# A change to a kernel

A Trainium2 kernel in raw Bass. Each change is traced through the code before it is run; then its result is given, and at the end why.

## The inputs

From the reference program:

~~~python
D_MODEL = 1024
BATCH = 1
SEQ = 512
DEPTH = 1
CHUNK = 64
A_HEADS = 8
A_HEAD_DIM = 64
A_WIDTH = A_HEADS * A_HEAD_DIM
A_LEFT_CHUNKS = 8
A_BAND = (A_LEFT_CHUNKS + 1) * CHUNK
REL_CLIP = 128
B_BLOCK = 128
B_GROUPS = 4
B_WIDTH = D_MODEL // 2
B_GROUP_DIM = B_WIDTH // B_GROUPS
C_WIDTH = D_MODEL // 2
C_BLOCKS = 8
C_BLOCK_DIM = C_WIDTH // C_BLOCKS
CONV_WIDTH = 4
LRU_C = 8.0
N_BRANCH = 3
IN_COLS = 3 * A_WIDTH + 2 * B_WIDTH + 2 * C_WIDTH + N_BRANCH * D_MODEL
N_GROUPS = 4
EXPERTS_PER_GROUP = 4
N_EXPERTS = N_GROUPS * EXPERTS_PER_GROUP
TOP_K = 2
D_EXPERT = D_MODEL // 2
EPS = 1e-6
kernel_name = 'hybrid_streaming_gated_trunk'
~~~

The reference program's inputs, by name, type and shape:

~~~text
x: float32 [1, 512, 1024]
norm1_g: float32 [1, 1024]
w_in: float32 [1, 1024, 6656]
b_gate: float32 [1, 3, 1024]
rel_bias: float32 [1, 8, 257]
sgu_norm_g: float32 [1, 512]
sgu_w: float32 [1, 4, 128, 128]
sgu_b: float32 [1, 4, 128]
conv_w: float32 [1, 4, 512]
conv_b: float32 [1, 512]
rg_wa: float32 [1, 8, 64, 64]
rg_ba: float32 [1, 512]
rg_wx: float32 [1, 8, 64, 64]
rg_bx: float32 [1, 512]
rg_lambda: float32 [1, 512]
w_branch: float32 [1, 3, 512, 1024]
w_out: float32 [1, 1024, 1024]
norm2_g: float32 [1, 1024]
router_grp_w: float32 [1, 1024, 4]
router_grp_b: float32 [1, 4]
router_exp_w: float32 [1, 1024, 16]
router_exp_b: float32 [1, 16]
exp_w_gate: float32 [1, 16, 1024, 512]
exp_w_up: float32 [1, 16, 1024, 512]
exp_w_down: float32 [1, 16, 512, 1024]
final_norm_g: float32 [1024]
~~~

## The kernel

This version passes the check below. Parts that the changes do not touch are left out, as marked.

~~~python
from collections import namedtuple
from contextlib import ExitStack
import concourse.bass as bass
from concourse import mybir
F32 = mybir.dt.float32
F32R = mybir.dt.float32r
BF16 = mybir.dt.bfloat16
I32 = mybir.dt.int32
ALU = mybir.AluOpType
ACT = mybir.ActivationFunctionType
AX = mybir.AxisListType
P = 128
TOK = 512
NT = TOK // P
D = 1024
KD = D // P
AW = 512
HEADS = 8
DH = AW // HEADS
CHUNK = 64
NPAIR = AW // P
CLIP = 128
LRU_C = 8.0
CONV = 4
NG = 4
EPG = 4
NE = NG * EPG
DE = D // 2
EPS = 1e-6
NEG = -1e30
Q0, K0, V0, U0, SV0, XG0, XR0, GL0 = (AW * i for i in range(8))
HI_SLOTS = 4
RAW_MIX = 4
AHEAD = 3
PER_PAIR = 5
PER_OUT = 9
B_SV = 0
B_V = 4
B_PAIR = 8
B_GATE = B_PAIR + PER_PAIR * NPAIR
B_OUT = B_GATE + PER_OUT * NPAIR
B_EXP = B_OUT + 8
PER_TILE = 12
PAIRED = 14
XR, KK, QQ, UU, XG = range(PER_PAIR)
BRANCH_ORDER = (2, 1, 0)
GROUPS = (((0, 3),), ((1, 3),), ((0, 1), (1, 1)), ((0, 2), (0, 0)), ((1, 2), (1, 0)))
TOGETHER = ((0, 1), (2,), (3, 4))
PER_ATT = len(GROUPS)
N_GROUPS = PER_ATT * NPAIR
LAST_STEP = N_GROUPS + 2
def parts(g):
    at, out = 0, []
    for h, i in GROUPS[g % PER_ATT]:
        out.append((h, i, at, P * (i + 1)))
        at += P * (i + 1)
    return out
PAR_LAM, PAR_CB, PAR_BA, PAR_BX, PAR_CW, PAR_GATE = (NPAIR * n for n in (0, 1, 2, 3, 4, 8))
N_PAR = PAR_GATE + 3 * KD
OVER = 7
MAX_TILES = NE + OVER
PER_EXPERT = TOK // P
SLOT_TILES = NE * PER_EXPERT + 1
ZERO_ROW = (SLOT_TILES - 1) * P
PLACED = (2, 3, 3)
BIG = 3.0e38
LO_DVE_0 = 32
LAST_BLOCKS = (((1, "g", 0, 0), (1, "g", 2, 0))
# ... lines 69 to 72 left out
def build(nc, a, out):
    slots = nc.dram_tensor("slots", [SLOT_TILES * P, D], F32, kind="Internal").ap()
    toep = nc.dram_tensor("toep", [HEADS, 3 * P], F32, kind="Internal").ap()
# ... lines 76 to 80 left out
    with ctx:
        def sem(name):
            return ctx.enter_context(nc.semaphore(name))
        def psum(name, shape, dt=F32):
            return ctx.enter_context(nc.psum_tensor(name, shape, dt))
        def sb(stack, name, shape, dt=F32):
            return stack.enter_context(nc.sbuf_tensor(name, shape, dt))
# ... lines 88 to 102 left out
        AREA_A, AREA_B = 30 * 256, 34 * 256
# ... lines 104 to 133 left out
        with ExitStack() as s2:
# ... lines 135 to 153 left out
            xT_lo = sb(s2, "xT_lo", [P, KD, P], F32R)
            hT_hi = sb(s2, "hT_hi", [P, DE // P, P], F32R)
            hT_lo = sb(s2, "hT_lo", [P, DE // P, P], F32R)
            silu = sb(s2, "silu", [P, DE])
# ... lines 158 to 162 left out
        def tile0_part(x, g):
            k = sum(PLACED[:g])
            return x[:, k:k + PLACED[g], :].rearrange("p k n -> p (k n)")
# ... lines 166 to 174 left out
        def score_home(g, h=0):
            return ps[:, (4, 5, 4 + h, 4, 5)[g % PER_ATT], :]
        def probsT_of(g):
            if g % 2 == 0:
                return probsT[:, :]
            return igate_decay[:, 0, :] if g // PER_ATT == NPAIR - 1 else macc[:, 1, :]
        def turned_x(t):
            return ps[:, 2 * t:2 * t + 2, :].rearrange("p a (b n) -> p (a b) n", n=P)
        def macc_of(k):
            return gate_buf[:, 3, :] if k % 2 == 0 else macc[:, 0, :]
        def probs_of(n):
            return probs_third[:, :] if n % 3 == 2 else probs[:, n % 3, :]
        one_hot = raw[:, 1, 0:NT * P]
        sel = first_lo[:, 0:NT, :]
        SUMS = ("acc0", "acc1", "acc2", "z0", "acc3", "z1", "second3", "z2", "z3")
        def summed(name):
            return SUMS.index(name) + 1
        def y_lo(t):
            return raw_mg[:, t, :]
        def y_hi(t):
            return raw_mg[:, 4 + t, :] if t < 3 else raw[:, 0, :]
        ps = psum("ps", [P, 8, 512])
        S = {n: sem(n) for n in (
# ... lines 198 to 208 left out
            "exp_in exp_done scattered tab "
            "x_even_in x_odd_in xT_ps xT_hi_done xT_done silu_done hid_done hT_ps hT_hi_done hT_done "
            "y_act y_even_stored y_odd_stored y_last_stored before_last_stored sel_ps sel_done z_ps "
            "y_sum y_sq y_stat y_rstd y_norm y_out dve_chain").split()}
        raw_in = [sem(f"raw_in{s}") for s in range(RAW_MIX)]
# ... lines 214 to 221 left out
        EVEN, ODD = (even_buf, even_in), (odd_buf, odd_in)
        def raw_buf(b):
            return raw[:, b % RAW_MIX, :] if b < B_EXP else even_buf[b - B_EXP]
        def landed(eng, b):
            if b < B_EXP:
                eng.wait_ge(raw_in[b % RAW_MIX], 16 * (b // RAW_MIX + 1))
            else:
                eng.wait_ge(even_in[b - B_EXP], 16)
        x_even, x_odd, y_even, y_odd = (xn2[:, n, :] for n in range(4))
        At = namedtuple("At", "i here here_count then then_count x x_in x_count y y_free y_count")
        def at_even(q):
            return At(2 * q, EVEN, 16 * q + 16, ODD, 16 * q + 16, x_odd, S["x_odd_in"], 16 * q + 16,
                      y_odd, S["y_odd_stored"], 16 * q)
        def at_odd(q):
            return At(2 * q + 1, ODD, 16 * q + 16, EVEN, 16 * q + 32, x_even, S["x_even_in"], 16 * q + 32,
                      y_even, S["y_even_stored"], 16 * q + 16)
        def at_last(n):
            count = 16 * (PAIRED // 2)
            return At(n + (PAIRED - 1), EVEN, n * 16 + count, EVEN, n * 16 + (count + 16),
                      x_even, S["x_even_in"], n * 16 + (count + 16), y_tile[:, :], S["y_last_stored"], n * 16)
        def loop_block(i, r):
            return i * PER_TILE + (B_EXP + 8 + r - PER_TILE)
        def place(at, r):
            (bufs, sems), count = (at.here, at.here_count) if r < PER_TILE else (at.then, at.then_count)
            return bufs[r % PER_TILE], sems[r % PER_TILE], count
        def lo_wait(eng, b):
            if b < B_EXP:
                eng.wait_ge(S["lo_pool"], b + 1)
            else:
                eng.wait_ge(S["lo_dve"], LO_DVE_0 + b - B_EXP + 1)
        def lo_wait_loop(eng, i, r):
            eng.wait_ge(S["lo_dve"], loop_block(i, r) - (B_EXP - 1 - LO_DVE_0))
        def split_hi(b):
            landed(nc.scalar, b)
            if b >= HI_SLOTS:
                nc.scalar.wait_ge(S["w_used"], b - HI_SLOTS + 1)
            nc.scalar.activation(w_hi[:, b % HI_SLOTS, :], raw_buf(b), ACT.Copy)\
                .then_inc(S["hi_act"], 1)
        def split_hi_loop(at, r):
            buf, landed_in, count = place(at, r)
            nc.scalar.wait_ge(landed_in, count)
            nc.scalar.wait_ge(S["w_used"], loop_block(at.i, r) - (HI_SLOTS - 1))
            nc.scalar.activation(w_hi[:, (8 + r) % HI_SLOTS, :], buf, ACT.Copy).then_inc(S["hi_act"], 1)
        def split_lo(eng, b):
            eng.wait_ge(S["hi_act"], b + 1)
            eng.tensor_tensor(w_lo[:, b % HI_SLOTS, :], raw_buf(b),
                              w_hi[:, b % HI_SLOTS, :].bitcast(F32), ALU.subtract)\
               .then_inc(S["lo_pool"] if b < B_EXP else S["lo_dve"], 1)
        def split_lo_loop(at, r):
            nc.vector.wait_ge(S["hi_act"], loop_block(at.i, r) + 1)
            nc.vector.tensor_tensor(w_lo[:, (8 + r) % HI_SLOTS, :], place(at, r)[0],
                              w_hi[:, (8 + r) % HI_SLOTS, :].bitcast(F32), ALU.subtract)\
               .then_inc(S["lo_dve"], 1)
        def pair_block(j, r):
            return B_PAIR + PER_PAIR * j + r
        def out_block(m, r):
            return B_GATE + PER_OUT * m + r
        def gate_steps(r):
            first = PER_ATT * (NPAIR - 1)
            return [first + r] if r < 6 else [first + 6, first + 7] if r == 6 else []
# ... lines 282 to 284 left out
            def rows2(w, k0, c0):
                return w[k0 * P:(k0 + 2) * P, c0:c0 + 512].rearrange("(k p) n -> p k n", p=P)
            def load(b, src, n_k):
                if b >= RAW_MIX:
                    lo_wait(sp, b - RAW_MIX)
                sp.dma_start(raw_buf(b).rearrange("p (k n) -> p k n", k=n_k), src).then_inc(raw_in[b % RAW_MIX], 16)
            def load_block(places, r, src):
                bufs, sems = places
                sp.dma_start(bufs[r].rearrange("p (k n) -> p k n", k=2), src).then_inc(sems[r], 16)
            def tile_source(e, before, r):
                if r < 4:
                    return rows2(w_g[e], 2 * r, 0)
                if r < 8:
                    return rows2(w_u[e], 2 * (r - 4), 0)
                return rows2(w_d[before], 2 * (r % 2), 512 * ((r - 8) // 2))
# ... lines 300 to 325 left out
            def cols(c0):
                return w_in[:, c0:c0 + P].rearrange("(k p) n -> p k n", p=P)
# ... lines 328 to 370 left out
            def load_rows(block, dst, landed_in, turned):
                sp.wait_ge(S["xT_ps"], turned)
                sp.dma_start(dst, slots[bass.ds(block * P, P), :]).then_inc(landed_in, 16)
            def rows_after(i, places):
                if places is EVEN:
                    load_rows((i + 1) * PER_EXPERT, x_odd, S["x_odd_in"], i)
                else:
                    load_rows((i + 1) * PER_EXPERT, x_even, S["x_even_in"], i)
# ... lines 379 to 484 left out
            def x2_power(t):
                pool.wait_ge(S["x2_stat"], t + 1)
                pool.tensor_tensor(stat[:, 5, t:t + 1], stat[:, 4, t:t + 1], minus_half[:, :], ALU.pow)\
                    .then_inc(S["x2_rstd"], 1)
# ... lines 489 to 502 left out
            def gather(k, dst, t):
                pool.indirect_dma_start(
                    dst, None, slots,
                    bass.IndirectOffsetOnAxis(ap=slot_idx[:, 2 * t + k:2 * t + k + 1], axis=0))\
                    .then_inc(got_in[k][t], 16)
# ... lines 508 to 519 left out
        def _(act):
            act.dma_start(g1_row[:, :], a["norm1_g"][0:1, :]).then_inc(S["g1_in"], 16)
            act.dma_start(probs[0:HEADS, 0, 0:2 * CLIP + 1], a["rel_bias"][0]).then_inc(S["relb_in"], 16)
            def x_square(t):
                act.wait_ge(x0_in[t], 16)
                if t > 0:
                    act.wait_ge(S["x0_sq_done"], t)
                act.activation(x0_sq[:, :], x0[:, t, :], ACT.Square, accum_out=stat[:, 0, t:t + 1])\
                   .then_inc(S["x0_sq_done"], 1)
            def x_hi(t):
                act.wait_ge(S["x0_turned"], t + 1)
                act.activation(xn_hi[:, :, t * P:(t + 1) * P], turned_x(t), ACT.Copy)\
                   .then_inc(S["xn_hi_done"], 1)
# ... lines 533 to 581 left out
            def attention(step):
                take_probsT(step - 3)
                exps(step - 1)
            def a_out_hi(jp):
                act.wait_ge(S["out_ps"], PER_ATT * (jp + 1))
                act.activation(br_hi[:, 0, jp, :], ps[:, 7, :], ACT.Copy).then_inc(S["a_hi"], 1)
            def take(b, dst, func):
                act.wait_ge(S["w_used"], b + 1)
                act.activation(dst, ps[:, b % 2, :], func).then_inc(S["taken"], 1)
            def c_hi(j):
                act.wait_ge(S["c_mid"], j + 1)
                act.activation(br_hi[:, 2, j, :], gx[:, :], ACT.Copy).then_inc(S["ch"], 1)
            def b_hi(j):
                act.wait_ge(S["b_mid"], j + 1)
                act.activation(br_hi[:, 1, j, :], gu[:, :], ACT.Copy).then_inc(S["bh"], 1)
# ... lines 597 to 660 left out
            def mg_hi_part(k):
                act.wait_ge(S["macc_done"], k + 1)
                act.activation(mg_hi[:, k, :], macc_of(k), ACT.Copy, scale=0.5).then_inc(S["mg_hi_done"], 1)
# ... lines 664 to 681 left out
                        for c in range(2):
                            mg_hi_part(2 * (m - 1) + c)
            for b in range(B_OUT + AHEAD, B_EXP):
                split_hi(b)
                if b == B_OUT + AHEAD:
                    for c in range(2):
                        mg_hi_part(KD - 2 + c)
            def x2_square(half, t):
                n = NT * half + t
                act.wait_ge(S["x2_done"], n + 1)
                if n > 0:
                    act.wait_ge(S["x2_sq"], n)
                act.activation(y_tile[:, 0:512], x_rows[:, t, 512 * half:512 * (half + 1)], ACT.Square,
                               accum_out=stat[:, 4 * half, t:t + 1]).then_inc(S["x2_sq"], 1)
            def take_turned(n):
                act.wait_ge(S["turned_ps"], n + 1)
                if n >= 4:
                    act.wait_ge(S["logits_ps"], n - 3)
                act.activation(quarters[:, n % 4, :], ps[:, 4, :], ACT.Copy).then_inc(S["turned_done"], 1)
            def x2_scale(t):
                act.wait_ge(S["x2_rstd"], t + 1)
                act.wait_ge(S["x2g_done"], NT + t + 1)
                act.activation(xn2[:, t, :], xn2[:, t, :], ACT.Copy, scale=stat[:, 5, t:t + 1])\
                   .then_inc(S["xn2_done"], 1)
            for t in range(NT):
                take_turned(t)
                x2_square(0, t)
            for t in range(NT):
                x2_square(1, t)
                if t == NT - 2:
                    split_hi(B_EXP)
                take_turned(NT + t)
                x2_scale(t)
                if t == NT - 2:
                    split_hi(B_EXP + 1)
                    split_hi(B_EXP + 2)
            def xT_hi_part(n, home=xT_hi):
                act.wait_ge(S["xT_ps"], n)
                act.activation(home[:, :, :].rearrange("p k n -> p (k n)"),
                               ps[:, 3:5, :].rearrange("p a n -> p (a n)"), ACT.Copy)\
                   .then_inc(S["xT_hi_done"], 1)
            def silu_part(used):
                act.wait_ge(S["w_used"], used)
                act.activation(silu[:, :], ps[:, 0, :], ACT.Silu).then_inc(S["silu_done"], 1)
            def hT_hi_part(n):
                act.wait_ge(S["hT_ps"], n)
                act.activation(hT_hi[:, :, :].rearrange("p k n -> p (k n)"), ps[:, 2, :], ACT.Copy)\
                   .then_inc(S["hT_hi_done"], 1)
            def y_part(used, at, block):
                n = at.i
                act.wait_ge(S["w_used"], used)
                act.wait_ge(at.y_free, at.y_count)
                act.activation(at.y, ps[:, 5:7, :].rearrange("p a n -> p (a n)"), ACT.Copy).then_inc(S["y_act"], 1)
                act.wait_ge(S["y_act"], n + 1)
                act.dma_start(slots[bass.ds(block * P, P), :], at.y).then_inc(at.y_free, 16)
            for name in ("y_even_stored", "y_odd_stored", "y_last_stored"):
                act.sem_inc(S[name], 16)
            act.sem_inc(S["y_act"], 1)
            split_hi(B_EXP + AHEAD)
            for g in range(3):
                act.wait_ge(S["xT0_ps"], g + 1)
                act.activation(tile0_part(xT_hi, g), ps[:, 5 + g, 0:P * PLACED[g]], ACT.Copy)\
                   .then_inc(S["xT0_hi_done"], 1)
                if g == 1:
                    act.wait_ge(S["exp_in"], 2)
                    act.activation(route[:, 4, 0:4 * NG], route[:, 3, 0:4 * NG], ACT.Exp)\
                       .then_inc(S["exp_done"], 1)
                    act.activation(route[:, 12, :], route[:, 10, :], ACT.Exp).then_inc(S["exp_done"], 1)
                    act.activation(att[:, 0, 0:1], minus_half[:, :], ACT.Silu)
            act.sem_inc(S["xT_hi_done"], 1)
            for r in range(1, 8):
                if r + AHEAD < 8:
                    split_hi(B_EXP + r + AHEAD)
                elif r + AHEAD == 8:
                    split_hi_loop(at_odd(0), 0)
                else:
                    split_hi_loop(at_odd(0), r + AHEAD - 8)
                if r == 4:
                    silu_part(B_EXP + 4)
                if r == 6:
                    xT_hi_part(2, first_hi)
            def tile(at, block=None, tile_index=None):
                i = at.i
                for r in range(PER_TILE):
                    split_hi_loop(at, r + AHEAD + 1)
                    if r == 3:
                        act.wait_ge(S["hid_done"], i)
                        silu_part(loop_block(i, 4))
                    if r == 4:
                        hT_hi_part(i)
                    if r == 6 and block is None:
                        block = block_of(tile_index)
                    if r == 8:
                        xT_hi_part(i + 2)
                y_part(loop_block(i, PER_TILE), at, block)
            def block_of(tile_index):
                return act.value_load(block_table[0:1, bass.ds(tile_index + 1, 1)], min_val=0,
                                      max_val=SLOT_TILES - 1)
            split_hi_loop(at_odd(0), AHEAD)
            tile(at_odd(0), 0)
            tile(at_even(1), PER_EXPERT)
            tile(at_odd(1), 2 * PER_EXPERT)
            act.wait_ge(S["tab"], 1)
            n_stop = act.value_load(tile_table[0:1, 0:1], min_val=NE - PAIRED, max_val=MAX_TILES - PAIRED)
            tiles = n_stop + PAIRED
            with act.Fori(2, PAIRED // 2) as q:
                tile(at_even(q), (2 * q - 1) * PER_EXPERT)
                tile(at_odd(q), 2 * q * PER_EXPERT)
            with act.Fori(1, n_stop) as n:
                tile(at_last(n), tile_index=n + (PAIRED - 2))
            def hT_hi_half(h):
                act.wait_ge(S["hT_ps"], tiles + h)
                act.activation(hT_hi[:, 2 * h:2 * h + 2, :].rearrange("p k n -> p (k n)"), ps[:, 2 + h, 0:2 * P], ACT.Copy)\
                   .then_inc(S["hT_hi_done"], 1)
            at = at_last(n_stop)
            hT_hi_part(at.i)
            for s in range(1, PER_TILE + 1):
                split_hi_loop(at, s + AHEAD)
                if s == 4:
                    act.wait_ge(S["sel_ps"], 1)
                    act.activation(sel.rearrange("p k n -> p (k n)"), ps[:, 4, :], ACT.Copy).then_inc(S["sel_done"], 1)
                if s == 6:
                    before_block = block_of(n_stop + (PAIRED - 2))
                    act.wait_ge(S["w_used"], loop_block(at.i, 6))
                    act.wait_ge(S["y_last_stored"], at.y_count)
                    act.activation(y_tile[:, :], ps[:, 5:7, :].rearrange("p a n -> p (a n)"), ACT.Copy)\
                       .then_inc(S["y_act"], 1)
                    act.wait_ge(S["y_act"], at.i + 1)
                    act.dma_start(slots[bass.ds(before_block * P, P), :], y_tile[:, :]).then_inc(S["before_last_stored"], 16)
                if s == 8:
                    act.wait_ge(S["hid_done"], at.i)
                    silu_part(loop_block(at.i, 8))
                if s == 10:
                    hT_hi_half(0)
            hT_hi_half(1)
            for c in range(2):
                act.wait_ge(S["w_used"], loop_block(tiles, 3 + c))
                act.activation(xT_hi[:, 4 * c:4 * c + 4, :].rearrange("p k n -> p (k n)"), ps[:, 5 + c, :], ACT.Copy)\
                   .then_inc(S["xT_hi_done"], 1)
            for t in range(NT):
                act.wait_ge(S["y_sum"], summed(f"z{t}"))
                if t > 0:
                    act.wait_ge(S["y_sq"], t)
                act.activation(xn2[:, 0, :], y_lo(t), ACT.Square, accum_out=stat[:, 6, t:t + 1])\
                   .then_inc(S["y_sq"], 1)
        @block.tensor
        def _(pe):
            def three(dst, hi_l, lo_l, hi_r, lo_r, start, stop):
                pe.matmul(dst, hi_l, hi_r, start=start, stop=False)
                pe.matmul(dst, hi_l, lo_r, start=False, stop=False)
                return pe.matmul(dst, lo_l, hi_r, start=False, stop=stop)
            def w(b, part):
                return (w_hi, w_lo)[part][:, b % HI_SLOTS, :]
            pe.wait_ge(S["ones_done"], 1)
            pe.wait_ge(S["g1_in"], 16)
            for n in range(2):
                mm = pe.matmul(ps[:, 6 + n, :], ones_row[:, :], g1_row[:, n * 512:(n + 1) * 512], start=True, stop=True)
            mm.then_inc(S["g1_spread"], 1)
            pe.wait_ge(S["ident_done"], 2)
            def turn_x0(t):
                pe.wait_ge(S["x0_norm"], NT if t == NT - 1 else t + 1)
                for k in range(KD):
                    mm = pe.transpose(ps[:, 2 * t + k // 4, (k % 4) * P:(k % 4 + 1) * P], x0[:, t, k * P:(k + 1) * P], ident[:, :])
                mm.then_inc(S["x0_turned"], 1)
            def rows_block(b, kp, lhs_hi, lhs_lo, bank):
                if b > 0:
                    lo_wait(pe, b)
                for t in range(NT):
                    if b == 0:
                        if t == 0:
                            turn_x0(0)
                            turn_x0(1)
                        elif t + 1 < NT:
                            turn_x0(t + 1)
                        if t == 0:
                            lo_wait(pe, b)
                        pe.wait_ge(S["xn_done"], t + 1)
                    for kk in range(2):
                        k = 2 * kp + kk
                        mm = three(ps[:, bank + t, :], lhs_hi[:, k, t * P:(t + 1) * P],
                                   lhs_lo[:, k, t * P:(t + 1) * P],
                                   w(b, 0)[:, kk * 512:(kk + 1) * 512], w(b, 1)[:, kk * 512:(kk + 1) * 512],
                                   k == 0, k == KD - 1)
                mm.then_inc(S["w_used"], 1)
            rows_block(B_SV, 0, xn_hi, xn_lo, 0)
            pe.wait_ge(S["chan_in"], 96)
            pe.transpose(ps[:, 6, 0:N_PAR], gx[0:N_PAR, 0:P], ident[0:N_PAR, 0:N_PAR])
            pe.wait_ge(S["sgu_raw"], 16)
            for g in range(4):
                mm = pe.transpose(ps[:, 7, g * P:(g + 1) * P], gu[:, g * P:(g + 1) * P], ident[:, :])
            mm.then_inc(S["sguT_ps"], 1)
            for kp in range(1, 4):
                rows_block(B_SV + kp, kp, xn_hi, xn_lo, 0)
            pe.wait_ge(S["sguT_done"], 1)
            for kp in range(4):
                rows_block(B_V + kp, kp, xn_hi, xn_lo, 4)
            def cols_piece(b, bank, ks):
                for k in ks:
                    mm = three(ps[:, bank, :], w(b, 0)[:, k * P:(k + 1) * P], w(b, 1)[:, k * P:(k + 1) * P],
                               xn_hi[:, k, :], xn_lo[:, k, :], k == 0, k == KD - 1)
                if ks[-1] == KD - 1:
                    mm.then_inc(S["w_used"], 1)
            def together(jp, which):
                rows = [[(PER_ATT * jp + n, i, at, w) for n in TOGETHER[which]
                         for hh, i, at, w in parts(n) if hh == h] for h in range(2)]
                return [(h, *x) for pair in zip(*rows) for h, x in enumerate(pair)]
            def key_pieces(jp, which):
                for (h0, *a), (h1, *b) in zip(together(jp, which)[0::2], together(jp, which)[1::2]):
                    w = a[-1]
                    piece = 2 * P if w > 2 * P else P
                    for k0 in range(0, w, piece):
                        for h, (g, i, at, _) in ((h0, a), (h1, b)):
                            yield h, g, i, at, k0, min(w, k0 + piece)
            def scores(step):
                jp, r = divmod(step, PER_ATT)
                which = [groups[0] for groups in TOGETHER].index(r) if r in (0, 2, 3) else None
                if which is None or not 0 <= jp < NPAIR:
                    return
                if r == 0:
                    pe.wait_ge(S["taken"], pair_block(jp, QQ) + 1)
                if step == 0:
                    pe.wait_ge(S["taken"], 8)
                else:
                    pe.wait_ge(S["biased"], step)
                for h, g, i, at, k0, k1 in key_pieces(jp, which):
                    rows, home = slice(h * DH, (h + 1) * DH), 0 if which == 1 else at
                    mm = pe.matmul(score_home(g, h)[:, home + k0:home + k1], qT[rows, jp % 2, i * P:(i + 1) * P],
                                   kT[rows, jp % 2, k0:k1], start=True, stop=True)
                mm.then_inc(S["scores_ps"], len(TOGETHER[which]))
            def turn_probs(g):
                if not 0 <= g < N_GROUPS:
# ... lines 913 to 937 left out
            def attention(step):
                times_v(step - 3)
                turn_probs(step - 2)
                scores(step)
# ... lines 942 to 1032 left out
            def totals():
                for u in range(NT):
                    mm = pe.matmul(ps[:, 2, 2 * NE:3 * NE], tri[:, 1, :], picked_bf[:, u, :],
                                   start=(u == 0), stop=(u == NT - 1))
                mm.then_inc(S["counts_ps"], 1)
# ... lines 1038 to 1056 left out
                    b = B_OUT + 4 + kp
                    if t == 0:
                        lo_wait(pe, b)
                    for kk in range(2):
                        k = 2 * kp + kk
                        mm = three(ps[:, t, :], mg_hi[:, k, t * P:(t + 1) * P], mg_lo[:, k, t * P:(t + 1) * P],
                                   w(b, 0)[:, kk * 512:(kk + 1) * 512], w(b, 1)[:, kk * 512:(kk + 1) * 512],
                                   k == 0, k == KD - 1)
                        if t == NT - 1 and kk == 1:
                            mm.then_inc(S["w_used"], 1)
                        elif k == KD - 1:
                            mm.then_inc(S["x2_ps"], 1)
                        for job, *which in beside.get((t, k), ()):
                            job(*which)
            counts(NT - 2)
            place0(0, 0)
            turn_half(1, NT - 1)
            place0(0, 1)
            half_logits(1, NT - 1)
            place0(0, 2)
            for g in range(3):
                place0(1, g)
            counts(NT - 1)
            place0(2, 0)
            place0(3, 0)
            for t in range(2, NT):
                place0(t, 1)
            def turn_x(rows, landed_in, count):
                pe.wait_ge(landed_in, count)
                for k in range(KD):
                    mm = pe.transpose(ps[:, 3 + k // 4, (k % 4) * P:(k % 4 + 1) * P],
                                      rows[:, k * P:(k + 1) * P], ident[:, :])
                mm.then_inc(S["xT_ps"], 1)
            def turn_h(n):
                pe.wait_ge(S["hid_done"], n)
                for k in range(DE // P):
                    mm = pe.transpose(ps[:, 2, k * P:(k + 1) * P], hid[:, k * P:(k + 1) * P], ident[:, :])
                mm.then_inc(S["hT_ps"], 1)
            def expert_block(slot, bank, k0, n_k, hi, lo):
                for kk in range(2):
                    k = k0 + kk
                    mm = three(ps[:, bank, :], hi[:, k, :], lo[:, k, :],
                               w_hi[:, slot, kk * 512:(kk + 1) * 512], w_lo[:, slot, kk * 512:(kk + 1) * 512],
                               k == 0, k == n_k - 1)
                mm.then_inc(S["w_used"], 1)
            for r in range(8):
                if r < 3:
                    pe.wait_ge(S["xT0_done"], r + 1)
                lo_wait(pe, B_EXP + r)
                expert_block(r % HI_SLOTS, r // 4, 2 * (r % 4), KD, xT_hi, xT_lo)
                if r == 0:
                    for t in range(2, NT):
                        place0(t, 2)
                    totals()
                    pe.sem_inc(S["xT_ps"], 1)
                if r == 5:
                    turn_x(x_odd, S["x_odd_in"], 16)
            def tile(at, hi=xT_hi, lo=xT_lo):
                i = at.i
                for r in range(PER_TILE):
                    if r == 0:
                        pe.wait_ge(S["xT_done"], i + 1)
                        pe.wait_ge(S["silu_done"], i)
                    if r == 4:
                        turn_h(i)
                    if r == 8:
                        turn_x(at.x, at.x_in, at.x_count)
                        pe.wait_ge(S["hT_done"], i)
                    lo_wait_loop(pe, i, r)
                    slot = (8 + r) % HI_SLOTS
                    if r < 8:
                        expert_block(slot, r // 4, 2 * (r % 4), KD, hi, lo)
                    else:
                        expert_block(slot, 5 + (r - 8) // 2, 2 * (r % 2), DE // P, hT_hi, hT_lo)
            tile(at_odd(0), first_hi, first_lo)
            tile(at_even(1))
            tile(at_odd(1))
            pe.wait_ge(S["tab"], 1)
            n_stop = pe.value_load(tile_table[0:1, 0:1], min_val=NE - PAIRED, max_val=MAX_TILES - PAIRED)
            tiles = n_stop + PAIRED
            with pe.Fori(2, PAIRED // 2) as q:
                tile(at_even(q))
                tile(at_odd(q))
            with pe.Fori(1, n_stop) as n:
                tile(at_last(n))
            def turn_h_half(h):
                pe.wait_ge(S["hid_done"], tiles + h)
                for k in range(2):
                    mm = pe.transpose(ps[:, 2 + h, k * P:(k + 1) * P], hid[:, (2 * h + k) * P:(2 * h + k + 1) * P],
                                      ident[:, :])
                mm.then_inc(S["hT_ps"], 1)
            def up_quarter(slot, bank, k0):
                for kk in range(4):
                    k = k0 + kk
                    mm = three(ps[:, bank, 0:256], xT_hi[:, k, :], xT_lo[:, k, :],
                               w_hi[:, slot, kk * 256:(kk + 1) * 256], w_lo[:, slot, kk * 256:(kk + 1) * 256],
                               k == 0, k == KD - 1)
                mm.then_inc(S["w_used"], 1)
            i = n_stop + (PAIRED - 1)
            pe.wait_ge(S["xT_done"], i + 1)
            pe.wait_ge(S["silu_done"], i)
            turn_h(i)
            pe.wait_ge(S["routed"], NT + 2)
            for t in range(NT):
                mm = pe.transpose(ps[:, 4, t * P:(t + 1) * P], one_hot[:, t * P:(t + 1) * P], ident[:, :])
            mm.then_inc(S["sel_ps"], 1)
            for s, (e, what, k0, c0) in enumerate(LAST_BLOCKS):
                lo_wait_loop(pe, i, s)
                slot = (8 + s) % HI_SLOTS
                if what == "g":
                    expert_block(slot, 0, k0, KD, xT_hi, xT_lo)
                elif what == "u":
                    up_quarter(slot, 1 if c0 == 0 else 7, k0)
                else:
                    if s == 2:
                        pe.wait_ge(S["hT_done"], i)
                    if s == PER_TILE:
                        pe.wait_ge(S["y_act"], tiles)
                        pe.wait_ge(S["hT_done"], tiles)
                    if s == PER_TILE + 2:
                        pe.wait_ge(S["hT_done"], tiles + 1)
                    expert_block(slot, 5 + c0 // 512, k0, DE // P, hT_hi, hT_lo)
                if s == 10:
                    turn_h_half(0)
                if s == PER_TILE:
                    turn_h_half(1)
            pe.wait_ge(S["sel_done"], 1)
            for t in range(NT):
                if t < NT - 1:
                    pe.wait_ge(got_in[1][t], 16)
                    for c in range(2):
                        if (t, c) == (2, 1):
                            pe.wait_ge(S["xT_done"], tiles + 1)
                        pe.matmul(ps[:, 2 * t + c, :], ident[:, :], y_hi(t)[:, 512 * c:512 * (c + 1)],
                                  start=True, stop=False)
                for c in range(2):
                    if t == 0:
                        pe.wait_ge(S["xT_done"], tiles + 1 + c)
                    for x in (xT_hi, xT_lo):
                        mm = pe.matmul(ps[:, 2 * t + c, :], sel[:, t, :],
                                       x[:, 4 * c:4 * c + 4, :].rearrange("p k n -> p (k n)"),
                                       start=(t == NT - 1 and x is xT_hi), stop=(x is xT_lo))
                mm.then_inc(S["z_ps"], 1)
        @block.vector
        def _(dve):
            chained = [0]
            def link(ins):
                chained[0] += 1
                ins.then_inc(S["dve_chain"], 1)
                dve.wait_ge(S["dve_chain"], chained[0])
            dve.sem_inc(S["lo_dve"], LO_DVE_0)
            dve.memset(ones_row[:, :], 1.0).then_inc(S["ones_done"], 1)
            dve.memset(wa_diag[:, :, :], 0.0).then_inc(S["consts_dve"], 1)
            dve.memset(wx_diag[:, :, :], 0.0).then_inc(S["consts_dve"], 1)
            dve.wait_ge(S["relb_in"], 16)
            dve.tensor_copy(probs[0:HEADS, 0, 2 * CLIP + 1:3 * P],
                            probs[0:HEADS, 0, 2 * CLIP:2 * CLIP + 1].to_broadcast([HEADS, P - 1]))\
               .then_inc(S["toep_filled"], 1)
            dve.wait_ge(S["g1_spread"], 1)
            g1_rows = ps[:, 6:8, :].rearrange("p a n -> p (a n)")
            def x_mean(t):
                dve.wait_ge(S["x0_sq_done"], t + 1)
                dve.tensor_scalar(stat[:, 0, t:t + 1], stat[:, 0, t:t + 1], 1.0 / D, EPS, ALU.mult, ALU.add)\
                   .then_inc(S["x0_stat"], 1)
            def x_lo(t):
                dve.wait_ge(S["xn_hi_done"], t + 1)
                dve.tensor_tensor(xn_lo[:, :, t * P:(t + 1) * P], turned_x(t),
                                  xn_hi[:, :, t * P:(t + 1) * P].bitcast(F32), ALU.subtract)\
                   .then_inc(S["xn_done"], 1)
            def x_normed(t):
                dve.wait_ge(S["x0_rstd"], t + 1)
                dve.scalar_tensor_tensor(out=x0[:, t, :], in0=x0[:, t, :], scalar=stat[:, 1, t:t + 1],
                                         in1=g1_rows, op0=ALU.mult, op1=ALU.mult)\
                   .then_inc(S["x0_norm"], 1)
            x_mean(0)
            x_normed(0)
            x_mean(1)
            x_normed(1)
            x_mean(2)
            x_lo(0)
            x_normed(2)
            x_mean(3)
            x_lo(1)
            x_normed(3)
            x_lo(2)
            x_lo(3)
            dve.wait_ge(S["sguT_ps"], 1)
            link(dve.tensor_copy(par[:, :], ps[:, 6, 0:N_PAR]))
            dve.tensor_copy(sgu_wT[:, :, :].rearrange("p g t -> p (g t)"), ps[:, 7, :])\
               .then_inc(S["sguT_done"], 1)
            lam = par[:, PAR_LAM:PAR_LAM + NPAIR]
            mag, e1, s1, s2, acc = (chan[:, n, :] for n in (0, 1, 4, 5, 6))
            link(dve.tensor_scalar(mag, lam, -1.0, None, ALU.mult))
            dve.tensor_tensor(mag, lam, mag, ALU.max).then_inc(S["sp_exp"], 1)
            dve.wait_ge(S["sp_exp"], 2)
            link(dve.tensor_scalar(s2, e1, 2.0, None, ALU.add))
            link(dve.reciprocal(s1, s2))
            link(dve.tensor_tensor(s1, s1, e1, ALU.mult))
            link(dve.tensor_tensor(s2, s1, s1, ALU.mult))
            terms = 9
            link(dve.tensor_scalar(acc, s2, 1.0 / (2 * terms + 1), 1.0 / (2 * terms - 1), ALU.mult, ALU.add))
            for n in range(terms - 2, -1, -1):
                link(dve.tensor_tensor(acc, acc, s2, ALU.mult))
                link(dve.tensor_scalar(acc, acc, 1.0 / (2 * n + 1), None, ALU.add))
            link(dve.tensor_tensor(acc, acc, s1, ALU.mult))
            link(dve.tensor_scalar(mag, lam, -1.0, 0.0, ALU.mult, ALU.max))
            link(dve.scalar_tensor_tensor(out=acc, in0=acc, scalar=2.0, in1=mag, op0=ALU.mult, op1=ALU.add))
            link(dve.tensor_scalar(chan[:, 3, :], acc, -LRU_C / 2, None, ALU.mult))
            dve.tensor_scalar(chan[:, 2, :], acc, LRU_C / 2, None, ALU.mult).then_inc(S["chan_done"], 1)
            link(dve.tensor_scalar(par[:, PAR_BA:PAR_BA + 2 * NPAIR], par[:, PAR_BA:PAR_BA + 2 * NPAIR], 0.5, None,
                                   ALU.mult))
            dve.tensor_scalar(par[:, PAR_GATE:N_PAR], par[:, PAR_GATE:N_PAR], 0.5, None, ALU.mult)\
               .then_inc(S["chan_done"], 1)
            dve.wait_ge(S["chan_done"], 2)
            link(dve.memset(xrT[:, 0:CONV - 1], 0.0))
            dve.wait_ge(S["sgu_in"], 32)
            for t in range(NT):
                dve.wait_ge(S["sv_sq"], t + 1)
                dve.tensor_scalar(stat[:, 2, t:t + 1], stat[:, 2, t:t + 1], 1.0 / AW, EPS, ALU.mult, ALU.add)\
                   .then_inc(S["sv_stat"], 1)
            for t in range(NT):
                dve.wait_ge(S["sv_rstd"], t + 1)
                dve.scalar_tensor_tensor(out=sv_rows[:, t, :], in0=sv_rows[:, t, :],
                                         scalar=stat[:, 3, t:t + 1], in1=sgu_g_sb[:, :],
                                         op0=ALU.mult, op1=ALU.mult).then_inc(S["sv_done"], 1)
            def bias_and_max(g):
                if not 0 <= g < N_GROUPS:
                    return
                jp, dst, sc = g // PER_ATT, probs_of(g), score_home(g)
                stats = att[:, g % 3, :]
                dve.wait_ge(S["scores_ps"], g + 1)
# ... lines 1288 to 1321 left out
            def attention(step):
                normalise(step - 2)
                bias_and_max(step - 1)
            def a_out_lo(jp):
                dve.wait_ge(S["a_hi"], jp + 1)
                dve.tensor_tensor(br_lo[:, 0, jp, :], ps[:, 7, :], br_hi[:, 0, jp, :].bitcast(F32),
                                  ALU.subtract).then_inc(S["a_ready"], 1)
# ... lines 1329 to 1352 left out
            def recurrence(j):
                dve.wait_ge(S["mult_done"], j + 1)
                link(dve.scalar_tensor_tensor(out=igate[:, :], in0=igate[:, :], scalar=0.5, in1=rgate[:, :],
                                              op0=ALU.mult, op1=ALU.mult))
                link(dve.tensor_tensor_scan(out=conv[:, :], data0=decay[:, :], data1=igate[:, :], initial=0.0,
                                            op0=ALU.mult, op1=ALU.add))
            def c_out(j):
                dve.wait_ge(S["taken"], pair_block(j, XG) + 1)
                dve.tensor_tensor(gx[:, :], gx[:, :], conv[:, :], ALU.mult).then_inc(S["c_mid"], 1)
# ... lines 1362 to 1419 left out
            def mg_lo_part(k):
                dve.wait_ge(S["mg_hi_done"], k + 1)
                dve.scalar_tensor_tensor(out=mg_lo[:, k, :], in0=macc_of(k), scalar=0.5,
                                         in1=mg_hi[:, k, :].bitcast(F32), op0=ALU.mult, op1=ALU.subtract)\
                   .then_inc(S["mg_done"], 1)
# ... lines 1425 to 1454 left out
            def spread(x, *shape):
                return x.unsqueeze(2).to_broadcast([P, *shape])
            def four(n):
                return route[:, 2, NT * n:NT * (n + 1)]
# ... lines 1459 to 1465 left out
            def x2_add(half, t):
                at = slice(512 * half, 512 * (half + 1))
                dve.tensor_tensor(x_rows[:, t, at], ps[:, t if half else 4 + t, :], x_rows[:, t, at], ALU.add)\
                   .then_inc(S["x2_done"], 1)
            def x2_weigh(half, t):
                at = slice(512 * half, 512 * (half + 1))
                dve.wait_ge(S["x2_done"], NT * half + t + 1)
                dve.tensor_tensor(xn2[:, t, at], x_rows[:, t, at], g2_rows[:, at], ALU.mult)\
                   .then_inc(S["x2g_done"], 1)
            def x2_mean(t):
                dve.wait_ge(S["x2_sq"], NT + t + 1)
                dve.scalar_tensor_tensor(out=stat[:, 4, t:t + 1], in0=stat[:, 4, t:t + 1], scalar=1.0 / D,
                                         in1=stat[:, 0, t:t + 1], op0=ALU.mult, op1=ALU.add)\
                   .then_inc(S["x2_stat"], 1)
# ... lines 1480 to 1518 left out
            def overflow_tiles(n, table, full):
                link(dve.tensor_tensor(weight, over, row(21 + n, NE, PER_EXPERT - 1), ALU.mult))
                link(dve.max(eight[:, 8 * n:8 * n + 8], weight.rearrange(flat)))
                dve.tensor_scalar(table[:, NE + 1:NE + 9], eight[:, 8 * n:8 * n + 8], -1.0,
                                  float(full), ALU.mult, ALU.add)
            def full_tables():
                overflow_tiles(1, tile_table, NE)
                dve.tensor_copy(block_table[:, 1:NE + 1], row(24, NE))
                dve.tensor_copy(tile_table[:, 1:NE + 1], row(23, NE)).then_inc(S["tab"], 1)
# ... lines 1528 to 1533 left out
            def last_tile_rows():
                for n in range(2):
                    link(dve.tensor_tensor(last_rows[:, n:n + 1], last_rows[:, n:n + 1], last_rows[:, 2:3], ALU.max))
                    dve.tensor_scalar(last_rows[:, n:n + 1], last_rows[:, n:n + 1], float(P), float(n * P),
                                      ALU.mult, ALU.add)
# ... lines 1539 to 1562 left out
            def choose_last():
                for t in range(NT):
                    last = dve.tensor_scalar(one_hot[:, t * P:(t + 1) * P], count_row[:, :], place_last[:, t:t + 1],
                                             None, ALU.is_equal)
                last.then_inc(S["routed"], 1)
            def shares_in():
                for n, (x, best, c, at) in enumerate(((logs[:, :, 0:NG], g_max, NG, 3),
                                                      (masked, e_max, NE, 10))):
                    dve.tensor_tensor(row(at, NT, c), x, spread(best, NT, c), ALU.subtract)\
                       .then_inc(S["exp_in"], 1)
# ... lines 1573 to 1581 left out
            def combine_weights():
                link(dve.tensor_tensor(total, w_first[:, 0, :], w_first[:, 1, :], ALU.add))
                link(dve.tensor_tensor(total, total, g_sum, ALU.mult))
                link(dve.reciprocal(total, total))
                for k in range(2):
                    link(dve.tensor_tensor(w_first[:, k, :], w_first[:, k, :], total, ALU.mult))
            x2_add(0, 0)
            dve.wait_ge(S["route_in"], 48)
            dve.tensor_tensor(router_w[:, :, :], router_w[:, :, :],
                              g2_col.unsqueeze(2).to_broadcast([P, KD, NG + NE]), ALU.mult)\
               .then_inc(S["consts_dve"], 1)
            for t in range(1, NT):
                x2_add(0, t)
            dve.memset(padded[:, :, NE:], BIG)
            link(dve.memset(rise[:, :, 0:1], -BIG))
            dve.wait_ge(S["g2_in"], 48)
            for t in range(NT):
                x2_weigh(0, t)
            dve.memset(start_bf[:, :], 1.0).then_inc(S["consts_dve"], 1)
            dve.wait_ge(S["consts_dve"], 4)
            dve.wait_ge(S["consts_pool"], 11)
            dve.tensor_copy(start_bf[0:1, :], route[0:1, 19, 0:NE]).then_inc(S["consts_dve"], 1)
            dve.wait_ge(S["x2_sq"], NT)
            link(dve.tensor_scalar(stat[:, 0, :], stat[:, 0, :], 1.0 / D, EPS, ALU.mult, ALU.add))
            for t in range(NT):
                if t < NT - 1:
                    dve.wait_ge(S["x2_ps"], t + 1)
                else:
                    dve.wait_ge(S["w_used"], B_EXP)
                x2_add(1, t)
                x2_weigh(1, t)
                x2_mean(t)
                if t == 0:
                    dve.wait_ge(S["logits_ps"], NT)
                    link(dve.tensor_copy(early, ps[:, 5, 0:NT * 32]))
                if t > 0:
                    send(t - 1)
                choose(t)
            send(NT - 1)
            def xT_lo_part(n, hi=xT_hi, lo=xT_lo):
                dve.wait_ge(S["xT_hi_done"], n)
                dve.tensor_tensor(lo[:, :, :].rearrange("p k n -> p (k n)"),
                                  ps[:, 3:5, :].rearrange("p a n -> p (a n)"),
                                  hi[:, :, :].rearrange("p k n -> p (k n)").bitcast(F32), ALU.subtract)\
                   .then_inc(S["xT_done"], 1)
            def hT_lo_part(n):
                dve.wait_ge(S["hT_hi_done"], n)
                dve.tensor_tensor(hT_lo[:, :, :].rearrange("p k n -> p (k n)"), ps[:, 2, :],
                                  hT_hi[:, :, :].rearrange("p k n -> p (k n)").bitcast(F32), ALU.subtract)\
                   .then_inc(S["hT_done"], 1)
            def hidden(used, n):
                dve.wait_ge(S["w_used"], used)
                dve.wait_ge(S["silu_done"], n)
                dve.tensor_tensor(hid[:, :], silu[:, :], ps[:, 1, :], ALU.mult).then_inc(S["hid_done"], 1)
            split_lo(dve, B_EXP)
            for g in range(3):
                if g > 0:
                    split_lo(dve, B_EXP + g)
                dve.wait_ge(S["xT0_hi_done"], g + 1)
                dve.tensor_tensor(tile0_part(xT_lo, g), ps[:, 5 + g, 0:P * PLACED[g]],
                                  tile0_part(xT_hi, g).bitcast(F32), ALU.subtract).then_inc(S["xT0_done"], 1)
                if g == 0:
                    shares_in()
            dve.sem_inc(S["xT_done"], 1)
            for r in range(3, 8):
                split_lo(dve, B_EXP + r)
            overflow_count()
            overflow_tiles(0, block_table, NE * PER_EXPERT)
            for r in range(AHEAD):
                split_lo_loop(at_odd(0), r)
                if r == 0:
                    xT_lo_part(2, first_hi, first_lo)
            hidden(B_EXP + 8, 1)
            def tile(at):
                i = at.i
                for r in range(PER_TILE):
                    split_lo_loop(at, r + AHEAD)
                    if r == 5:
                        hT_lo_part(i)
                    if r == 8:
                        dve.wait_ge(S["hT_ps"], i)
                        hidden(loop_block(i, 8), i + 1)
                    if r == 9:
                        xT_lo_part(i + 2)
            tile(at_odd(0))
            full_tables()
            last_tile()
            tile(at_even(1))
            last_tile_rows()
            gather_swaps()
            tile(at_odd(1))
            gather_order()
            tile(at_even(2))
            share_of(0)
            share_of(1)
            tile(at_odd(2))
            combine_weights()
            dve.wait_ge(S["tab"], 1)
            n_stop = dve.value_load(tile_table[0:1, 0:1], min_val=NE - PAIRED, max_val=MAX_TILES - PAIRED)
            tiles = n_stop + PAIRED
            with dve.Fori(3, PAIRED // 2) as q:
                tile(at_even(q))
                tile(at_odd(q))
            choose_last()
            with dve.Fori(1, n_stop) as n:
                tile(at_last(n))
            def hidden_half(h):
                at = slice(256 * h, 256 * (h + 1))
                dve.wait_ge(S["w_used"], loop_block(tiles, 2 * h - 2))
                dve.tensor_tensor(hid[:, at], silu[:, at], ps[:, 7 if h else 1, 0:256], ALU.mult)\
                   .then_inc(S["hid_done"], 1)
            def hT_lo_half(h):
                dve.wait_ge(S["hT_hi_done"], tiles + h)
                dve.tensor_tensor(hT_lo[:, 2 * h:2 * h + 2, :].rearrange("p k n -> p (k n)"), ps[:, 2 + h, 0:2 * P],
                                  hT_hi[:, 2 * h:2 * h + 2, :].rearrange("p k n -> p (k n)").bitcast(F32),
                                  ALU.subtract).then_inc(S["hT_done"], 1)
            at = at_last(n_stop)
            hT_lo_part(at.i)
            for s in range(PER_TILE + 1):
                if s == PER_TILE:
                    hT_lo_half(1)
                split_lo_loop(at, s + AHEAD)
                if s == 9:
                    dve.wait_ge(S["hT_ps"], at.i)
                    dve.wait_ge(S["silu_done"], tiles)
                    hidden_half(0)
                if s == 10:
                    hT_lo_half(0)
                    hidden_half(1)
            def first_sum(t):
                dve.wait_ge(got_in[0][t], 16)
                dve.scalar_tensor_tensor(out=y_lo(t), in0=y_lo(t), scalar=w_first[:, 0, t:t + 1],
                                         in1=x_rows[:, t, :], op0=ALU.mult, op1=ALU.add)\
                   .then_inc(S["y_sum"], 1)
            def second_sum(t):
                dve.wait_ge(got_in[1][t], 16)
                dve.wait_ge(S["y_sum"], summed(f"acc{t}"))
                dve.scalar_tensor_tensor(out=y_lo(t), in0=y_hi(t), scalar=w_first[:, 1, t:t + 1],
                                         in1=y_lo(t), op0=ALU.mult, op1=ALU.add).then_inc(S["y_sum"], 1)
            def last_sum(t):
                dve.wait_ge(S["z_ps"], t + 1)
                dve.wait_ge(S["y_sum"], summed(f"acc{t}" if t < NT - 1 else f"second{t}"))
                dve.scalar_tensor_tensor(out=y_lo(t), in0=ps[:, 2 * t:2 * t + 2, :].rearrange("p a n -> p (a n)"),
                                         scalar=w_first[:, 1, t:t + 1], in1=y_lo(t), op0=ALU.mult, op1=ALU.add)\
                   .then_inc(S["y_sum"], 1)
            def y_lo_half(c):
                dve.wait_ge(S["xT_hi_done"], tiles + 1 + c)
                dve.tensor_tensor(xT_lo[:, 4 * c:4 * c + 4, :].rearrange("p k n -> p (k n)"), ps[:, 5 + c, :],
                                  xT_hi[:, 4 * c:4 * c + 4, :].rearrange("p k n -> p (k n)").bitcast(F32),
                                  ALU.subtract).then_inc(S["xT_done"], 1)
            def last_mean(t):
                dve.wait_ge(S["y_sq"], t + 1)
                dve.tensor_scalar(stat[:, 6, t:t + 1], stat[:, 6, t:t + 1], 1.0 / D, EPS, ALU.mult, ALU.add)\
                   .then_inc(S["y_stat"], 1)
            def last_norm(t, at=slice(0, D)):
                dve.wait_ge(S["y_rstd"], t + 1)
                dve.scalar_tensor_tensor(out=y_lo(t)[:, at], in0=y_lo(t)[:, at], scalar=stat[:, 7, t:t + 1],
                                         in1=gf_rows[:, at], op0=ALU.mult, op1=ALU.mult)\
                   .then_inc(S["y_norm"], 1)
            dve.wait_ge(S["x_again"], 32)
            first_sum(0)
            y_lo_half(0)
            first_sum(1)
            y_lo_half(1)
            first_sum(2)
            last_sum(0)
            first_sum(3)
            last_sum(1)
            last_mean(0)
            second_sum(3)
            last_sum(2)
            last_mean(1)
            last_norm(0)
            last_sum(3)
            last_mean(2)
            last_norm(1)
            last_mean(3)
            last_norm(2)
            for c in range(2):
                last_norm(3, slice(512 * c, 512 * (c + 1)))
_INS = ("x", "norm1_g", "w_in", "b_gate", "rel_bias", "sgu_norm_g", "sgu_w", "sgu_b", "conv_w", "conv_b",
        "rg_wa", "rg_ba", "rg_wx", "rg_bx", "rg_lambda", "w_branch", "w_out", "norm2_g", "router_grp_w",
        "router_grp_b", "router_exp_w", "router_exp_b", "exp_w_gate", "exp_w_up", "exp_w_down", "final_norm_g")
def kernel(**inputs):
    import numpy as np
    import concourse.bacc as bacc
    from concourse.bass_utils import run_bass_kernel_spmd
    nc = bacc.Bacc("TRN2", target_bir_lowering=False, num_devices=1)
    arrays, args = {}, {}
    for name in _INS:
        x = np.ascontiguousarray(inputs[name])
        arrays[f"in_{name}"] = x
        args[name] = nc.dram_tensor(f"in_{name}", x.shape, mybir.dt.from_np(x.dtype), kind="ExternalInput").ap()
    out = nc.dram_tensor("out", (1, TOK, D), F32, kind="ExternalOutput").ap()
    build(nc, args, out)
    r = run_bass_kernel_spmd(nc, [arrays], core_ids=[0])
    return r.results[0]["out"]
~~~

## The check

Each version is built for the chip and then run in the instruction-level simulator with its race detector on. The run must end, and the outputs must be finite and agree with the reference within bounds. A version can fail by a data race, a semaphore race, a deadlock, NaN or inf, wrong values, a read of memory that it has not written, or a refusal by the build. The simulator fills memory that was never written with NaN and refuses most reads of bytes that still belong to an earlier tile.

## Change 1, to the kernel above

~~~diff
--- before.py
+++ after.py
@@ -794,7 +794,6 @@
                 act.activation(hT_hi[:, 2 * h:2 * h + 2, :].rearrange("p k n -> p (k n)"), ps[:, 2 + h, 0:2 * P], ACT.Copy)\
                    .then_inc(S["hT_hi_done"], 1)
             at = at_last(n_stop)
-            hT_hi_part(at.i)
             for s in range(1, PER_TILE + 1):
                 split_hi_loop(at, s + AHEAD)
                 if s == 4:
@@ -1169,6 +1168,7 @@
                     up_quarter(slot, 1 if c0 == 0 else 7, k0)
                 else:
                     if s == 2:
+                        pe.wait_ge(S["y_act"], i)
                         pe.wait_ge(S["hT_done"], i)
                     if s == PER_TILE:
                         pe.wait_ge(S["y_act"], tiles)
@@ -1696,6 +1696,8 @@
                                   hT_hi[:, 2 * h:2 * h + 2, :].rearrange("p k n -> p (k n)").bitcast(F32),
                                   ALU.subtract).then_inc(S["hT_done"], 1)
             at = at_last(n_stop)
+            dve.wait_ge(S["hT_ps"], at.i)
+            dve.tensor_copy(hT_hi[:, :, :].rearrange("p k n -> p (k n)"), ps[:, 2, :]).then_inc(S["hT_hi_done"], 1)
             hT_lo_part(at.i)
             for s in range(PER_TILE + 1):
                 if s == PER_TILE:
~~~

### Trace

1. The diff, hunk by hunk.
- Hunk 1 (ScalarE): drops `hT_hi_part(at.i)`, with its wait `hT_ps >= i`, its Copy of bank 2 into `hT_hi`, and one `hT_hi_done` increment.
- Hunk 2 (TensorE): adds `pe.wait_ge(S["y_act"], i)` at `s == 2` of the last blocks.
- Hunk 3 (VectorE): adds a wait `hT_ps >= at.i` and a `tensor_copy` of `ps[:, 2, :]` into `hT_hi` that increments `hT_hi_done`.

2. Indices. On all three engines i = n_stop + 13 and tiles = i + 1. With n_stop = 2: i = 15, tiles = 16. Tiles 1 to 14 have run (`at_last(1)` is tile 14). `loop_block(i, r)` = 12i + B_EXP - 4 + r.

3. Is the new copy's read of bank 2 ordered? `turn_h(15)` raises `hT_ps` to 15 on its last transpose, and VectorE waits for 15. The former reader of bank 2 on ScalarE, `hT_hi_part(14)`, precedes `hT_lo_part(14)` through `hT_hi_done`, then `hidden(…, 15)`, whose `hid_done` 15 gates `turn_h(15)`. Bank 2 now has one reading engine at this point.

4. Is the write of `hT_hi` ordered behind tile 14's down matmuls, which read it at r = 8 to 11? They precede `turn_h(15)` on TensorE. The Trainium skill, "PSUM — Partial Sum Buffer", states that matmuls start and complete in program order, so `hT_ps` 15 covers them. VectorE's own earlier read in `hT_lo_part(14)` raised `hT_done` 14, which TensorE awaited before those matmuls.

5. Same-engine read after write: `hT_lo_part(15)` begins with `dve.wait_ge(S["hT_hi_done"], n)`. ScalarE brought the count to 14 in tile 14, and VectorE had seen 14. The new copy makes it 15, so the subtract waits for the copy's completion.

6. Could ScalarE supply the 15 instead? Its next increment is `hT_hi_half(0)`, behind `hT_ps >= tiles` = 16. That needs `turn_h_half(0)`, hence `hid_done` 16 from `hidden_half(0)`, which VectorE issues at s = 9, after it has passed `hT_hi_done >= 15`. Increments run 14 (ScalarE), 15 (VectorE), 16, 17 (ScalarE), each ordered, and `hT_lo_half` waits for 16 and 17 as before. ScalarE's write of `hT_hi[:, 0:2]` follows the copy through the same chain.

7. What else did the removed call order? TensorE's down blocks from s = 2 write banks 5 and 6, which `y_part` of tile 14 reads on ScalarE. Before, `hT_hi_part(15)` stood behind `y_part`'s `act.wait_ge(S["y_act"], n + 1)`, and `hT_done` 15 carried that to TensorE. That chain is gone, so the question is whether hunk 2 waits for the right count. `act.sem_inc(S["y_act"], 1)` gives 1. `y_part` of tile 1 gives 2, tile 7 gives 8, tile 14 gives 15. The wait is `y_act >= 15`: exactly tile 14's copy. The next increment (16, ScalarE s = 6) waits for `w_used >= loop_block(15, 6)`, which lies after TensorE's s = 2, so only one increment can meet the wait. Lines 69 to 72, the rest of `LAST_BLOCKS`, are left out; the printed `hT_done` wait sits in the same branch, so the new wait runs where it does.

8. The removed `hT_ps >= 15` wait on ScalarE: the following instructions carry their own waits. `split_hi_loop` has `landed_in` and `w_used`, the `sel` copy has `sel_ps` (raised after `turn_h(i)`), and `silu_part` has `hid_done >= at.i`. None leaned on `hT_ps`.

9. Deadlock? `y_part(14)` needs `w_used >= loop_block(14, 12)`, reached when tile 14 ends on TensorE, and `y_last_stored`, unchanged. It needs nothing from TensorE's s >= 2. VectorE's wait for `hT_ps` 15 precedes its `split_lo_loop(at, 3)`. `turn_h(15)` needs `xT_done` 16, `silu_done` 15 and `hid_done` 15, all raised inside tile 14. Blocks s = 0, 1, 2 were split in tile 14 (r + AHEAD = 12, 13, 14). VectorE already stalled here on `hT_hi_done` 15, itself behind `hT_ps` 15, so no new cycle forms.

10. Operands. The copy reads PSUM `[128, 512]` fp32, one PSUM input, and writes `hT_hi`, F32R `[128, 4, 128]` flattened to 512. VectorE may read PSUM. It already writes F32R from a PSUM input in `hT_lo_part`, by `tensor_tensor`; on `tensor_copy` into float32r the Trainium skill does not say. Values do not depend on which way the copy rounds, provided that it does round to float32r as the ScalarE Copy did: `hT_lo` is bank 2 minus the stored `hT_hi` bits, so hi + lo then still restores the value for `three`.

11. Weighing. No fault follows from the printed lines. The riskiest exposure is TensorE's overwrite of banks 5 and 6 against `y_part(14)`, closed by `pe.wait_ge(S["y_act"], i)`; the riskiest new access, the bank 2 read, is closed by `dve.wait_ge(S["hT_ps"], at.i)`. The residual risks are a build refusal of the F32R copy and a complaint about two engines incrementing `hT_hi_done`, which step 6 finds ordered. The version should pass.

Verdict before the run: it passes the check (chance of passing: 85 in 100).

### Result

The version passed the check. It also gave the right result on a Trainium2 chip.

## Why change 1 passed

A near version failed with a data race:

~~~text
PsumBankConflict: PSUM bank conflict (core 0): PE WRITE(ps) and the earlier Activation READ(ps) both use PSUM bank 5, partitions 0-31, and nothing orders them: the earlier instruction is Activation instruction #513 and engine PE is only synchronized with Activation instructions through #511.
Prior Instruction I-2273 : ACT Activation wait:S[y_last_stored]>=R[Activation_tmp_2179] out=[dt.float32@y_tile_set:[[1024, 128], [1, 1024]]] in=[dt.float32@ps_set+2560:[[4096, 128], [1, 1024]], 0, 1, 0] func=ActivationFunctionType.Copy  update:S[y_act]++1
[cut]
~~~

From that version to this one:

~~~diff
--- before.py
+++ after.py
@@ -1169,4 +1169,5 @@
                 else:
                     if s == 2:
+                        pe.wait_ge(S["y_act"], i)
                         pe.wait_ge(S["hT_done"], i)
                     if s == PER_TILE:
~~~

The weak place is PSUM banks 5 and 6. From `s == 2` of the last blocks, TensorE's `expert_block(slot, 5 + c0 // 512, …)` overwrites them, while `y_part` of the tile before reads `ps[:, 5:7, :]` on ScalarE. In the original, `hT_hi_part(at.i)` stood on ScalarE behind `act.wait_ge(S["y_act"], n + 1)`, so `hT_hi_done`, then `hT_done`, carried that read's completion to TensorE. With the copy on VectorE, `hT_done` carries nothing of it.

The added `pe.wait_ge(S["y_act"], i)` restores the order: `act.sem_inc(S["y_act"], 1)` gives 1 and tile n's copy gives n + 1, so tile i - 1's copy gives exactly i.

The near version lacks only that wait. Its message names a PE write to bank 5 and I-2273, a ScalarE Copy from `ps_set+2560` (5 × 512) into `y_tile` that waits on `y_last_stored` and raises `y_act`: likely `y_part` under `at_last`. The message cuts the PE instruction, likely the first down matmul at `s == 2`.

The deciding rule is in the message and in the Trainium skill, "PSUM — Partial Sum Buffer": two engines on one bank × quadrant need a semaphore between them; unordered, they can collide and the reader can get wrong data. The near version on a chip: not run.

The trace in hindsight. Step 7 decided it: it found the order that left with `hT_hi_part(at.i)` and counted `y_act` to i; the near version's bank 5 conflict confirms the first, and the pass with the added wait confirms the second. Step 7 rested partly on the left-out rest of `LAST_BLOCKS` (that `s == 2` is a down block), as step 7 said; n_stop = 2 in step 2 was a sample value. The result settles both doubts of step 11: the build accepted the VectorE `tensor_copy` into F32R `hT_hi`, the chip run gave right values, and the race detector raised nothing on two engines incrementing `hT_hi_done`.

To carry over. When an instruction moves to another engine, list the waits that stood before it on the old engine and check which consumers of its semaphore relied on them, here a PSUM bank's reader against the next matmul into that bank. Recount the replacing wait from the semaphore's initial increment.
